# Scratch outputs and waits around the ScalarE sum-of-squares passes in the mix and down-projection phases of the RWKV7/GLA block

A Trainium2 kernel in raw Bass, reviewed for correctness before it was run.

## The reference

~~~python
import jax
import jax.numpy as jnp
from jax import lax
import numpy as np
D_MODEL = 2048
BATCH = 1
SEQ = 256
DEPTH = 1
GRID_W = 64
CTX_LEN = 256
RWKV_HEADS = 16
RWKV_HEAD_DIM = 64
RWKV_WIDTH = RWKV_HEADS * RWKV_HEAD_DIM
DECAY_LORA = 96
ICL_LORA = 96
GATE_LORA = 64
RWKV_GN_EPS = 64e-5
GLA_HEADS = 4
GLA_KEY_DIM = 128
GLA_VAL_DIM = 256
GLA_QK_WIDTH = GLA_HEADS * GLA_KEY_DIM
GLA_V_WIDTH = GLA_HEADS * GLA_VAL_DIM
GLA_GATE_LORA = 16
GLA_TAU = 16.0
GLA_CHUNK = 64
GLA_NORM_EPS = 1e-5
D_FF_RAW = -(-8 * D_MODEL // 3)
D_FF = -(-D_FF_RAW // 256) * 256
NORM_EPS = 1e-6
RWKV_SPLITS = (RWKV_WIDTH, RWKV_WIDTH, RWKV_WIDTH, DECAY_LORA, DECAY_LORA, ICL_LORA, ICL_LORA, GATE_LORA)
GLA_SPLITS = (GLA_QK_WIDTH, GLA_QK_WIDTH, GLA_V_WIDTH, GLA_V_WIDTH, GLA_GATE_LORA, GLA_GATE_LORA)
RWKV_IN = sum(RWKV_SPLITS)
MIX_IN = RWKV_IN + sum(GLA_SPLITS)
N_IN = MIX_IN + 2 * D_MODEL
kernel_name = 'hybrid_rwkv7_gla_gated_dit_block'
def split_cols(p, sizes):
    return jnp.split(p, [int(i) for i in np.cumsum(sizes)[:-1]], axis=-1)
def rms_norm(x, g):
    xf = x.astype(jnp.float32)
    y = xf * lax.rsqrt(jnp.mean(xf * xf, axis=-1, keepdims=True) + NORM_EPS)
    return (y * g).astype(x.dtype)
def modulate(h, shift, scale):
    return h * (1.0 + scale) + shift
def centred_shift_mix(p, mu):
    prev = jnp.pad(p[:, :-1], ((0, 0), (1, 0), (0, 0)))
    nxt = jnp.pad(p[:, 1:], ((0, 0), (0, 1), (0, 0)))
    return p + mu * (0.5 * (prev + nxt) - p)
def to_col_major(t):
    b, n, ch = t.shape
    rows = n // GRID_W
    return t.reshape(b, rows, GRID_W, ch).swapaxes(1, 2).reshape(b, n, ch)
def from_col_major(t):
    b, n, ch = t.shape
    rows = n // GRID_W
    return t.reshape(b, GRID_W, rows, ch).swapaxes(1, 2).reshape(b, n, ch)
def rwkv7_scan(r, w, k, v, kk, a, s0, reverse, want_out):
    xs = tuple(jnp.moveaxis(t, 1, 0) for t in (w, k, v, kk, a))
    if want_out:
        xs = xs + (jnp.moveaxis(r, 1, 0),)
    def step(s, inp):
        w_t, k_t, v_t, kk_t, a_t = inp[:5]
        sa = jnp.einsum('bhvk,bhk->bhv', s, kk_t)
        s = (s * w_t[:, :, None, :] - sa[..., None] * (kk_t * a_t)[:, :, None, :]
             + v_t[..., None] * k_t[:, :, None, :])
        if not want_out:
            return s, None
        return s, jnp.einsum('bhvk,bhk->bhv', s, inp[5])
    s, ys = lax.scan(step, s0, xs, reverse=reverse)
    return s, (jnp.moveaxis(ys, 0, 1) if want_out else None)
def rwkv7_mixer(p, lp, s0_f, s0_b, want_out):
    bsz, n, _ = p.shape
    r, k, v, wd_f, wd_b, ad_f, ad_b, gd = split_cols(p, RWKV_SPLITS)
    def heads(t):
        return t.reshape(bsz, n, RWKV_HEADS, RWKV_HEAD_DIM)
    kk = heads((k * lp['rwkv_k_k']).astype(jnp.float32))
    kk = kk / jnp.maximum(jnp.linalg.norm(kk, axis=-1, keepdims=True), 1e-12)
    rh, vh = heads(r), heads(v)
    y_sum, bonus, states = 0.0, 0.0, []
    for d, (wd, ad, s0) in enumerate(((wd_f, ad_f, s0_f), (wd_b, ad_b, s0_b))):
        w_log = -jax.nn.softplus(-(lp['rwkv_w0'][d] + jnp.tanh(wd) @ lp['rwkv_w2'][d])) - 0.5
        decay = jnp.exp(-jnp.exp(w_log.astype(jnp.float32)))
        a = jax.nn.sigmoid(lp['rwkv_a0'][d] + ad @ lp['rwkv_a2'][d])
        kd = heads(k * (1.0 + (a - 1.0) * lp['rwkv_k_a']))
        s, y = rwkv7_scan(rh, heads(decay), kd, vh, kk, heads(a), s0, d == 1, want_out)
        states.append(s)
        if want_out:
            y_sum = y_sum + y
            bonus = bonus + jnp.sum(rh * kd * lp['rwkv_r_k'], axis=-1, keepdims=True) * vh
    if not want_out:
        return None, states[0], states[1]
    y_sum = y_sum.astype(jnp.float32)
    mean = jnp.mean(y_sum, axis=-1, keepdims=True)
    var = jnp.var(y_sum, axis=-1, keepdims=True)
    gn = ((y_sum - mean) * lax.rsqrt(var + RWKV_GN_EPS)).reshape(bsz, n, RWKV_WIDTH)
    gn = gn * lp['rwkv_ln_g'] + lp['rwkv_ln_b']
    g = jax.nn.sigmoid(gd) @ lp['rwkv_g2']
    return (gn + bonus.reshape(bsz, n, RWKV_WIDTH)) * g, states[0], states[1]
def gla_chunked(q, k, v, log_a, s0, want_out):
    bsz, n, h, _ = k.shape
    dv = v.shape[-1]
    nc = n // GLA_CHUNK
    def to_chunks(t):
        return jnp.moveaxis(t.reshape(bsz, nc, GLA_CHUNK, h, t.shape[-1]), 1, 0).swapaxes(2, 3)
    in_chunk = jnp.tril(jnp.ones((GLA_CHUNK, GLA_CHUNK), dtype=bool))[:, :, None]
    xs = (to_chunks(k), to_chunks(v), to_chunks(log_a))
    if want_out:
        xs = xs + (to_chunks(q),)
    def step(s, inp):
        k_c, v_c, la_c = inp[:3]
        b = jnp.cumsum(la_c.astype(jnp.float32), axis=2)
        b_end = b[:, :, -1:, :]
        s_next = (jnp.exp(b_end)[:, :, 0, :, None] * s
                  + jnp.einsum('bhsd,bhsv->bhdv', k_c * jnp.exp(b_end - b), v_c))
        if not want_out:
            return s_next, None
        q_c = inp[3]
        o_inter = jnp.einsum('bhtd,bhdv->bhtv', q_c * jnp.exp(b), s)
        diff = jnp.where(in_chunk, b[:, :, :, None, :] - b[:, :, None, :, :], -jnp.inf)
        att = jnp.einsum('bhtd,bhsd,bhtsd->bhts', q_c, k_c, jnp.exp(diff))
        return s_next, o_inter + jnp.einsum('bhts,bhsv->bhtv', att, v_c)
    s, o = lax.scan(step, s0, xs)
    if want_out:
        o = jnp.moveaxis(o.swapaxes(2, 3), 0, 1).reshape(bsz, n, h, dv)
    return s, o
def gla_mixer(p, lp, s0_f, s0_b, want_out):
    bsz, n, _ = p.shape
    q, k, v, g, ad_f, ad_b = split_cols(p, GLA_SPLITS)
    def heads(t):
        return t.reshape(bsz, n, GLA_HEADS, -1)
    q = heads(q) * GLA_KEY_DIM ** -0.5
    k, v = heads(k), heads(v)
    la = [heads(jax.nn.log_sigmoid((ad @ lp['gla_alpha_up'][d] + lp['gla_alpha_b'][d]).astype(jnp.float32)) / GLA_TAU)
          for d, ad in enumerate((ad_f, ad_b))]
    def flip(t):
        return jnp.flip(t, axis=1)
    s_f, o_f = gla_chunked(q, k, v, la[0], s0_f, want_out)
    s_b, o_b = gla_chunked(flip(q), flip(k), flip(v), flip(la[1]), s0_b, want_out)
    if not want_out:
        return None, s_f, s_b
    o = (o_f + flip(o_b)).astype(jnp.float32)
    o = o * lax.rsqrt(jnp.mean(o * o, axis=-1, keepdims=True) + GLA_NORM_EPS)
    o = o.reshape(bsz, n, GLA_V_WIDTH) * lp['gla_norm_g']
    return o * jax.nn.silu(g), s_f, s_b
def merge_branches(p_gate, y_a, y_b, lp):
    g_a, g_b = jnp.split(p_gate, 2, axis=-1)
    m = jax.nn.sigmoid(g_a) * (y_a @ lp['w_rwkv_up']) + jax.nn.sigmoid(g_b) * (y_b @ lp['w_gla_up'])
    return m @ lp['w_out']
def swiglu(h, lp):
    return (jax.nn.silu(h @ lp['ffn_w_gate']) * (h @ lp['ffn_w_up'])) @ lp['ffn_w_down']
def trunk_layer(x, ctx, c, c_ctx, lp, last):
    bsz = x.shape[0]
    mod_x = jax.nn.silu(c) @ lp['ada_w'] + lp['ada_b']
    mod_c = jax.nn.silu(c_ctx) @ lp['ada_w'] + lp['ada_b']
    shx1, scx1, gx1, shx2, scx2, gx2 = [t[:, None, :] for t in jnp.split(mod_x, 6, axis=-1)]
    shc1, scc1, gc1, shc2, scc2, gc2 = jnp.split(mod_c, 6, axis=-1)
    hx = modulate(rms_norm(x, lp['norm_pre_mix']), shx1, scx1)
    hc = modulate(rms_norm(ctx, lp['norm_pre_mix']), shc1, scc1)
    px = hx @ lp['w_in']
    pc = hc @ (lp['w_in'][:, :MIX_IN] if last else lp['w_in'])
    zero_r = jnp.zeros((bsz, RWKV_HEADS, RWKV_HEAD_DIM, RWKV_HEAD_DIM), jnp.float32)
    zero_g = jnp.zeros((bsz, GLA_HEADS, GLA_KEY_DIM, GLA_VAL_DIM), jnp.float32)
    yc_a, sr_f, sr_b = rwkv7_mixer(centred_shift_mix(pc[..., :RWKV_IN], lp['shift_mu']), lp, zero_r, zero_r, not last)
    yx_a, _, _ = rwkv7_mixer(centred_shift_mix(px[..., :RWKV_IN], lp['shift_mu']), lp, sr_f, sr_b, True)
    yc_b, sg_f, sg_b = gla_mixer(pc[..., RWKV_IN:MIX_IN], lp, zero_g, zero_g, not last)
    yx_b, _, _ = gla_mixer(to_col_major(px[..., RWKV_IN:MIX_IN]), lp, sg_f, sg_b, True)
    yx_b = from_col_major(yx_b)
    x = x + gx1 * rms_norm(merge_branches(px[..., MIX_IN:], yx_a, yx_b, lp), lp['norm_post_mix'])
    hx = modulate(rms_norm(x, lp['norm_pre_ffn']), shx2, scx2)
    x = x + gx2 * rms_norm(swiglu(hx, lp), lp['norm_post_ffn'])
    if not last:
        ctx = ctx + gc1 * rms_norm(merge_branches(pc[..., MIX_IN:], yc_a, yc_b, lp), lp['norm_post_mix'])
        hc = modulate(rms_norm(ctx, lp['norm_pre_ffn']), shc2, scc2)
        ctx = ctx + gc2 * rms_norm(swiglu(hc, lp), lp['norm_post_ffn'])
    return x, ctx
def setup_inputs(seed: int = 0) -> dict:
    key = jax.random.key(seed)
    ks = jax.random.split(key, 31)
    L, D, W = DEPTH, D_MODEL, RWKV_WIDTH
    def nrm(i, shape, std):
        return std * jax.random.normal(ks[i], shape, jnp.float32)
    def uni(i, shape, lo, hi):
        return jax.random.uniform(ks[i], shape, jnp.float32, lo, hi)
    return {
        'x': nrm(0, (BATCH, SEQ, D), 1.0),
        'c': nrm(1, (BATCH, D), 1.0),
        'ctx': nrm(2, (BATCH, CTX_LEN, D), 1.0),
        'c_ctx': nrm(3, (D,), 1.0),
        'ada_w': nrm(4, (L, D, 6 * D), 0.5 * D ** -0.5),
        'ada_b': nrm(5, (L, 6 * D), 0.02),
        'norm_pre_mix': 1.0 + nrm(6, (L, D), 0.05),
        'norm_post_mix': 1.0 + nrm(7, (L, D), 0.05),
        'norm_pre_ffn': 1.0 + nrm(8, (L, D), 0.05),
        'norm_post_ffn': 1.0 + nrm(9, (L, D), 0.05),
        'w_in': nrm(10, (L, D, N_IN), D ** -0.5),
        'shift_mu': uni(11, (L, RWKV_IN), 0.0, 1.0),
        'rwkv_w0': uni(12, (L, 2, W), -6.0, -1.0),
        'rwkv_w2': nrm(13, (L, 2, DECAY_LORA, W), 0.5 * DECAY_LORA ** -0.5),
        'rwkv_a0': nrm(14, (L, 2, W), 0.1),
        'rwkv_a2': nrm(15, (L, 2, ICL_LORA, W), ICL_LORA ** -0.5),
        'rwkv_g2': nrm(16, (L, GATE_LORA, W), GATE_LORA ** -0.5),
        'rwkv_k_k': 0.85 + nrm(17, (L, W), 0.05),
        'rwkv_k_a': 1.0 + nrm(18, (L, W), 0.05),
        'rwkv_r_k': nrm(19, (L, RWKV_HEADS, RWKV_HEAD_DIM), 0.1),
        'rwkv_ln_g': 1.0 + nrm(20, (L, W), 0.1),
        'rwkv_ln_b': nrm(21, (L, W), 0.02),
        'w_rwkv_up': nrm(22, (L, W, D), W ** -0.5),
        'gla_alpha_up': nrm(23, (L, 2, GLA_GATE_LORA, GLA_QK_WIDTH), 0.5 * GLA_GATE_LORA ** -0.5),
        'gla_alpha_b': uni(24, (L, 2, GLA_QK_WIDTH), 0.0, 4.0),
        'gla_norm_g': 1.0 + nrm(25, (L, GLA_V_WIDTH), 0.1),
        'w_gla_up': nrm(26, (L, GLA_V_WIDTH, D), GLA_V_WIDTH ** -0.5),
        'w_out': nrm(27, (L, D, D), D ** -0.5),
        'ffn_w_gate': nrm(28, (L, D, D_FF), D ** -0.5),
        'ffn_w_up': nrm(29, (L, D, D_FF), D ** -0.5),
        'ffn_w_down': nrm(30, (L, D_FF, D), D_FF ** -0.5),
    }
def reference(x, c, ctx, c_ctx, ada_w, ada_b, norm_pre_mix, norm_post_mix, norm_pre_ffn, norm_post_ffn,
              w_in, shift_mu, rwkv_w0, rwkv_w2, rwkv_a0, rwkv_a2, rwkv_g2, rwkv_k_k, rwkv_k_a, rwkv_r_k,
              rwkv_ln_g, rwkv_ln_b, w_rwkv_up, gla_alpha_up, gla_alpha_b, gla_norm_g, w_gla_up, w_out,
              ffn_w_gate, ffn_w_up, ffn_w_down):
    for i in range(DEPTH):
        lp = {
            'ada_w': ada_w[i], 'ada_b': ada_b[i],
            'norm_pre_mix': norm_pre_mix[i], 'norm_post_mix': norm_post_mix[i],
            'norm_pre_ffn': norm_pre_ffn[i], 'norm_post_ffn': norm_post_ffn[i],
            'w_in': w_in[i], 'shift_mu': shift_mu[i],
            'rwkv_w0': rwkv_w0[i], 'rwkv_w2': rwkv_w2[i], 'rwkv_a0': rwkv_a0[i], 'rwkv_a2': rwkv_a2[i],
            'rwkv_g2': rwkv_g2[i], 'rwkv_k_k': rwkv_k_k[i], 'rwkv_k_a': rwkv_k_a[i], 'rwkv_r_k': rwkv_r_k[i],
            'rwkv_ln_g': rwkv_ln_g[i], 'rwkv_ln_b': rwkv_ln_b[i], 'w_rwkv_up': w_rwkv_up[i],
            'gla_alpha_up': gla_alpha_up[i], 'gla_alpha_b': gla_alpha_b[i], 'gla_norm_g': gla_norm_g[i],
            'w_gla_up': w_gla_up[i], 'w_out': w_out[i],
            'ffn_w_gate': ffn_w_gate[i], 'ffn_w_up': ffn_w_up[i], 'ffn_w_down': ffn_w_down[i],
        }
        x, ctx = trunk_layer(x, ctx, c, c_ctx, lp, i == DEPTH - 1)
    return x
_drawn_inputs = setup_inputs
def setup_inputs(seed=0):
    import zlib
    import numpy as np
    out = dict(_drawn_inputs(seed))
    spreads = {}
    factors = {'norm_post_mix': 3.478,
     'norm_pre_ffn': 2.846,
     'norm_post_ffn': 3.782,
     'rwkv_w2': 6.865,
     'rwkv_a0': 7.985,
     'rwkv_k_k': 3.161,
     'rwkv_k_a': 2.995,
     'rwkv_ln_g': 3.288,
     'rwkv_ln_b': 8.0,
     'gla_alpha_up': 3.468}
    for name, (base, spread) in spreads.items():
        noise = np.random.default_rng([zlib.crc32(name.encode()), seed]).standard_normal(out[name].shape)
        drawn = base * np.exp(spread * noise) if base else spread * noise
        out[name] = jnp.asarray(drawn.astype(out[name].dtype))
    for name, factor in factors.items():
        out[name] = (out[name] * factor).astype(out[name].dtype)
    return out
~~~

## The kernel before

This version failed with a data race:

~~~text
RaceCondition: Single-core race (core 0)
WRITE(o_junk_12696) without proper synchronization with prior op WRITE(o_junk_12696) which is Activation instruction #647, but this WRITE is only synchronized with Activation instructions through #644.
Prior Instruction I-13096 : ACT Activation out=[dt.float32@o_junk_12696_set:[[512, 128], [1, 1]]] in=[dt.float32@ones_set:[[128, 128], [1, 1]], 0, 1, 0] func=ActivationFunctionType.Sqrt 
Current Instruction I-13098 : ACT Activation wait:S[o_out_ready]>=1 out=[dt.float32@o_junk_12696_set:[[512, 128], [1, 512]], dt.float32@o_stat_12703_set:[[20, 128], [1, 1]]] in=[dt.float32@o_out4_set:[[512, 128], [1, 512]], 0, 1, 0] func=ActivationFunctionType.Square  update:S[o_out_squared]++1
~~~

Parts that the change does not touch are left out, as marked.

~~~python
import math
from contextlib import ExitStack
import concourse.bass as bass
from concourse import mybir
D = 2048
SEQ = 256
CTX = 256
GRID_W = 64
GRID_H = SEQ // GRID_W
RH, RD = 16, 64
RW = RH * RD
LORA = 96
GLORA = 64
GH, GK, GV = 4, 128, 256
GQW, GVW = GH * GK, GH * GV
GLR = 16
FF = 5632
P = 128
KT = D // P
TOK = CTX + SEQ
RWKV_IN = 3 * RW + 4 * LORA + GLORA
MIX_IN = RWKV_IN + 2 * GQW + 2 * GVW + 2 * GLR
PAIRS = RW // P
C = 64
NCH = TOK // C
NORM_EPS = 1e-6
GN_EPS = 64e-5
GLA_EPS = 1e-5
GLA_TAU = 16.0
DECAY_TOP = math.exp(-0.5)
REF = DECAY_TOP * C / 2
f32 = mybir.dt.float32
f32r = mybir.dt.float32r
ALU = mybir.AluOpType
ACT = mybir.ActivationFunctionType
PARAM_ROWS = [("norm_pre_mix", KT), ("norm_post_mix", KT), ("norm_pre_ffn", KT), ("norm_post_ffn", KT),
# ... lines 37 to 44 left out
PROWS = -(-_n // P)
T_R, T_K, T_V, T_GQ, T_GK, T_GV, T_GG, T_GATE = 0, 8, 16, 24, 28, 32, 40, 48
T_LORA = 80
N_PX = 86
LORA_COLS = [3 * RW + LORA * n for n in range(5)] + [RWKV_IN + 2 * GQW + 2 * GVW]
RAW = 4
TILE = 2048
KH = 8
LATE = 2 * KT
LATE_N = 6 * KT - LATE
LATE_CW = 2048
LATE_FOLDS = LATE_N * P // LATE_CW
def b32(ap):
    return ap.bitcast(f32)
def hybrid_block(nc, A, out):
    top = ExitStack()
    def dram(name, shape):
        return nc.dram_tensor(name, shape, f32, kind="Internal").ap()
    live = []
    def sem(name):
        live.append(nc.alloc_semaphore(name=name))
        return live[-1]
    def end_phase():
# ... lines 68 to 78 left out
        for s in live:
            nc.release_semaphore(s)
# ... lines 81 to 89 left out
    def alloc(stack, name, shape, dt=f32):
        return stack.enter_context(nc.sbuf_tensor(name, shape, dt))
    def psum(stack, name, cols):
        cols = -(-cols // 512) * 512
        return stack.enter_context(nc.psum_tensor(name, [P, cols], f32))
    with top:
        ident = alloc(top, "ident", [P, P])
        ones = alloc(top, "ones", [P, P])
        head_ones = alloc(top, "head_ones", [P, P])
        prm = alloc(top, "prm", [P, PROWS * P])
# ... lines 100 to 106 left out
        class Raw:
            def __init__(self, stack, tag):
                self.slots = alloc(stack, f"{tag}_w_raw", [P, RAW, TILE])
                self.landed = [nc.alloc_semaphore(name=f"{tag}_w_landed{n}") for n in range(RAW)]
# ... lines 111 to 214 left out
def phase_inputs(nc, A, env):
    alloc, psum, sem, col = (env[k] for k in ("alloc", "psum", "sem", "col"))
    ident, ones, head_ones, prm, modv = (env[k] for k in ("ident", "ones", "head_ones", "prm", "modv"))
    h_hi, h_lo = env["h_hi"], env["h_lo"]
    one_minus_mu, half_mu, one_minus_ka = env["one_minus_mu"], env["half_mu"], env["one_minus_ka"]
# ... lines 220 to 265 left out
    CW = 512
    PANELS = LATE * P // CW
    TILES = 4 * PANELS
    def panel(p):
        return p // 2 + PANELS // 2 * (p % 2)
    with ExitStack() as st:
# ... lines 272 to 294 left out
        with nc.Block() as block:
            @block.gpsimd
            def _(pool):
# ... lines 298 to 306 left out
                make(pool.memset(c_cols[:], 0.0))
                make(pool.memset(ones[:], 1.0))
                make(pool.memset(sel[:], 0.0))
                for g in range(4):
# ... lines 311 to 333 left out
            def _(pe):
# ... lines 335 to 345 left out
                def square_sums(q):
                    pe.wait_ge(s_sq, q + 1)
                    for k in range(4 * q, 4 * q + 4):
                        last = pe.matmul(p_ss[:], ones[:], sq[:, k, :], start=k == 0, stop=k == KT - 1)
                    last.then_inc(s_ss, 1)
                def columns(p):
# ... lines 352 to 381 left out
            def _(act):
# ... lines 383 to 390 left out
                act.wait_ge(s_ssall, 1)
                act.activation(rstd[:], rstd[:], ACT.Sqrt).then_inc(s_std, 1)
                for k in range(KT):
                    if k % 4 == 0:
# ... lines 395 to 475 left out
W_IN_SEGMENTS = [(0, 4, True, T_R), (RW, 8, False, T_K), (RWKV_IN, 2, True, T_GQ),
                 (RWKV_IN + GQW, 6, False, T_GK), (RWKV_IN + 2 * GQW + GVW, 4, True, T_GG)]
GLA_GATES = 16
# ... lines 479 to 658 left out
LATE_STEPS = {0: [(1, 0, 0, cg) for cg in range(2)],
# ... lines 660 to 663 left out
LATE_ORDER = [(k0 + per * i, cg + step * i) for n, seg in enumerate(W_IN_SEGMENTS) for i in range(seg[1] // 2)
# ... lines 665 to 707 left out
class Gates:
    STAGES = 4
    def __init__(self, stack, env, A):
# ... lines 711 to 714 left out
        self.landed = [nc.alloc_semaphore(name=f"gate_w_landed{n}") for n in range(2)]
# ... lines 716 to 756 left out
def phase_rwkv_pre(nc, A, out, env):
# ... lines 758 to 782 left out
    N_ST = 3
    with ExitStack() as st:
# ... lines 785 to 814 left out
        with nc.Block() as block:
# ... lines 816 to 903 left out
            def _(act):
# ... lines 905 to 931 left out
                for j in range(PAIRS):
# ... lines 933 to 948 left out
                    act.wait_ge(s_mx, j + 1)
                    act.activation(nrm[:, b, :], nrm[:, b, :], ACT.Sqrt).then_inc(s_nrm, 1)
                    if j == 0:
                        gates.copy(act, 3)
# ... lines 953 to 1044 left out
def phase_rwkv_scan(nc, A, out, env, y_sum, yb, raw):
# ... lines 1046 to 1048 left out
    GROW = 5
# ... lines 1050 to 1054 left out
    with ExitStack() as st:
# ... lines 1056 to 1082 left out
        S = pair_of("S", [U8, C])
# ... lines 1084 to 1088 left out
        BANK = 512
        STRICT, INCL, LOWER, LEVEL = range(4)
        HEAD = [slice(0, C), slice(C, P)]
# ... lines 1092 to 1115 left out
        LAST = NCH - 1
        HALVES = [(c, d) for c in range(NCH) for d in range(2)]
# ... lines 1118 to 1165 left out
        with nc.Block() as block:
# ... lines 1167 to 1349 left out
            def _(pe):
                pe.wait_ge(sm("init", 0), 16)
                pe.wait_ge(sm("cleared", 0), 2)
                UNITS = [(j, h) for i in range(U8) for j, h in ((i, 0), ((i + U8 // 2) % U8, 1))]
# ... lines 1354 to 1468 left out
GLA_COPY = {4: 6, 8: 8, 13: 10}
def phase_gla(nc, A, out, env):
    alloc, psum, sem, col, px = (env[k] for k in ("alloc", "psum", "sem", "col", "px"))
    ident, ones, yb_d = (env[k] for k in ("ident", "ones", "yb_d"))
    BT = SEQ // P
    LEVELS = 8
    VT = GVW // P
    ORDER = [(l, d) for l in range(LEVELS) for d in range(2)]
    (s_w, s_lx, s_q, s_k, s_v, s_g, s_zero, s_z, s_zc, s_abs, s_exp, s_ln, s_la, s_b, s_qp, s_kp, s_vp, s_vt, s_vtc,
     s_be, s_bx, s_kc, s_kt, s_ktc, s_S, s_Sc, s_qb, s_qbm, s_diff, s_e, s_Q, s_K, s_att, s_sel, s_sel2, s_o, s_oc,
     s_osq, s_oss, s_std, s_sqrt, s_rec, s_sig, s_silu, s_yb1, s_yb, s_st, s_v2, s_mask) = \
        [sem(f"g_{n}") for n in
         ("weights_landed", "lora_landed", "q_landed", "k_landed", "v_landed", "g_landed", "zeroed", "gate_products",
# ... lines 1482 to 1491 left out
    with ExitStack() as st:
# ... lines 1493 to 1506 left out
        B = [alloc(st, f"B{d}", [P, GH, TOK]) for d in range(2)]
        kc = alloc(st, "kc", [P, GH, CTX])
        kct = alloc(st, "kct", [P, GH, BT, P])
        S = [alloc(st, f"g_S{d}", [P, GH, GV]) for d in range(2)]
        qb = [alloc(st, f"qb{d}", [P, GH, SEQ]) for d in range(2)]
        E = alloc(st, "E", [P, 2, GH, SEQ])
        Q = alloc(st, "Q", [P, 2, GH, SEQ])
        K = alloc(st, "K", [P, 2, GH, SEQ])
# ... lines 1515 to 1524 left out
        with nc.Block() as block:
# ... lines 1526 to 1564 left out
            def _(act):
# ... lines 1566 to 1623 left out
                for n in range(VT // 2):
# ... lines 1625 to 1627 left out
                    act.wait_ge(s_oc, n + 1)
                    act.activation(osq[:, 2 * n:2 * n + 2, :], o[:, 2 * n:2 * n + 2, :], ACT.Square).then_inc(s_osq, 1)
                act.wait_ge(s_std, GH)
                act.activation(rec, rec, ACT.Sqrt).then_inc(s_sqrt, 1)
                act.wait_ge(s_g, 16)
                act.activation(vp[:], gr[:], ACT.Sigmoid).then_inc(s_sig, 1)
# ... lines 1634 to 1731 left out
            def _(pe):
# ... lines 1733 to 1816 left out
                for h in range(GH):
                    pe.wait_ge(s_osq, h + 1)
                    for f in range(2):
                        last = pe.matmul(pl[h][:, 0:SEQ], ones[:], osq[:, 2 * h + f, :], start=f == 0, stop=f == 1)
                    last.then_inc(s_oss, 1)
                pe.wait_ge(s_oc, VT // 2)
                gates.multiply(pe, 112 + 7 * len(ORDER), 32)
def weights(t):
    return t[0, :, :].rearrange("(k p) n -> p k n", p=P)
def two_banks(p, part):
    return p[:].rearrange("p (f a t) -> p f a t", f=2, a=2)[:, :, part]
T_MERGE, T_OUT, T_UP = 2 * D * RW // (P * TILE), D * D // (P * TILE), 2 * D * FF // (P * TILE)
def first_merge(A):
    return [weights(A["w_gla_up"])[:, :, 256 * n:256 * n + 256] for n in range(RAW)], (KH, 256)
def first_ffn_up(A):
    w = [weights(A[n]) for n in ("ffn_w_gate", "ffn_w_up")]
    return [w[n // 2][:, KH * (n % 2):KH * (n % 2 + 1), 0:256] for n in range(RAW)], (KH, 256)
def first_ffn_down(A):
    w = weights(A["ffn_w_down"])
    return [w[:, n:n + 1, :] for n in range(RAW)], (1, TILE)
def phase_mix(nc, A, out, env, y, ya, yb, m, h2, hid, slots, raw, place):
    psum, sem, Ring, col, ident, ones = (env[k] for k in ("psum", "sem", "Ring", "col", "ident", "ones"))
    tile_no, bodies, mm_wide, modv, px = (env[k] for k in ("tile_no", "bodies", "mm_wide", "modv", "px"))
    post_d, head_ones, x1_d, row_d = (env[k] for k in ("post_d", "head_ones", "x1_d", "row_d"))
    s_pin, s_mean, s_cen, s_sq, s_var, s_ve, s_sqrt, s_rec, s_spread, s_gn, s_aff, s_b, s_y, s_pick = \
        [sem(f"b_{n}") for n in ("post_landed", "means", "centred", "squared", "variances", "variances_copied", "std",
                                 "rstd", "rstd_spread", "normed", "affine", "bonus_added", "y_ready", "picks_landed")]
    s_yahi, s_yalo = [sem(f"b_{n}") for n in ("rwkv_hi", "rwkv_lo")]
    s_g = [sem(f"m_gates_landed{g}") for g in range(2)]
    s_sig, s_low, s_sum, s_gated, s_m, s_hi, s_lo = (sem(f"m_{n}") for n in (
        "sigmoid", "low_half_copied", "summed", "gated", "merged", "hi", "lo"))
    s_gcol, s_gcst, s_row, s_x, s_o, s_osq, s_og, s_ms_sum, s_ms, s_std, s_r, s_x1, s_x1sq, s_diag, s_T, s_hb, s_hhi, s_hlo, \
        s_st = (sem(f"o_{n}") for n in (
            "gain_columns", "gain_rows_stored", "gain_row_landed", "x_landed", "out_ready", "out_squared", "out_gained",
            "squares_added", "mean_squares", "std", "rstd", "x1_ready", "x1_squared", "diagonals", "h_transposed", "h_ready", "h_hi",
            "h_lo", "x1_stored"))
    s_flow, s_gate, s_fsig, s_a, s_up, s_fb, s_fhi, s_flo = (sem(f"f_{n}") for n in (
        "low_half_copied", "gate_summed", "sigmoid", "silu", "up_summed", "hidden", "hi", "lo"))
    wa, wb, wo = weights(A["w_rwkv_up"]), weights(A["w_gla_up"]), weights(A["w_out"])
    wg, wu = weights(A["ffn_w_gate"]), weights(A["ffn_w_up"])
    NT = KT // 2
    NU = FF // 512
    CH = PAIRS // 2
    HD = 2 * PAIRS
    m_lo_ring = place("m_w_lo", 32, [P, RAW, TILE], f32r)
    sq = place("b_sq", 80, [P, PAIRS, SEQ])
    post = place("b_post", 88, [P, 2 * PAIRS, SEQ])
    gated = place("m_gated", 104, [P, KT, SEQ])
    low = place("m_low", 120, [P, 2, SEQ])
    gate = place("m_gate", 122, [P, 2, 2, SEQ])
    work = place("m_work", 126, [P, 2, 2, SEQ])
    row = place("o_gain_row", 64, [P, D])
    og = place("o_gained", 72, [P, 4, 512])
    f_hi = place("f_w_hi", 90, [P, 2, TILE], f32r)
    f_lo = place("f_w_lo", 106, [P, 2, TILE], f32r)
    sig = place("f_sig", 122, [P, 2, SEQ])
    up = place("f_up", 124, [P, 2, SEQ])
    half = place("f_low", 126, [P, 2, 2, SEQ])
    stage = place("f_stage", 130, [P, 2, SEQ])
    x = place("o_x", 132, [P, 2, D])
    hb = place("o_h", 148, [P, 2, 2, SEQ])
    junk = place("o_junk", 152, [P, 512])
    diag = place("o_diag", 154, [P, 2, P])
    spread = place("b_spread", 64, [P, PAIRS, P])
    pick = place("b_pick", 68, [P, PAIRS, HD])
    rs = place("b_rstd", 130, [P, SEQ])
    gcol = place("o_gain_cols", 155, [P, 2, KT])
    gain = place("o_gain", 155.125, [P, KT])
    stat = place("o_stat", 81, [P, 4, 5])
    with ExitStack() as st:
        ring = Ring(st, "m", raw, 0, parts=(slots, m_lo_ring))
        fring = Ring(st, "f", raw, T_MERGE + T_OUT, split=2, parts=(f_hi, f_lo))
        with ExitStack() as st_p:
            pp = [psum(st_p, f"m_up{g}", 1024) for g in range(2)]
            pm = [psum(st_p, f"pm{n}", 512) for n in range(CH)]
        with ExitStack() as st_p:
            banks = [psum(st_p, f"o_out{n}", 512) for n in range(8)]
            po = banks[4:] + banks[:4]
        with ExitStack() as st_p:
            pT = [psum(st_p, f"o_turned{n}", 512) for n in range(8)][4:]
        pf = [[psum(st, f"pf_{g}{b}", 1024) for b in range(2)] for g in range(2)]
        def two(t, n):
            return t[:, 2 * n:2 * n + 2, :].rearrange("p f t -> p (f t)")
        with nc.Block() as block:
            @block.sync
            def _(sp):
                def load_gate(t):
                    if t >= 2:
                        sp.wait_ge(s_gated, t - 1)
                    at = T_GATE + (KT if t < NT else 0) + 2 * (t % NT)
                    sp.dma_start(gate[:, t % 2], px[at:at + 2, :, CTX:].rearrange("f p t -> p f t"))\
                      .then_inc(s_g[t % 2], 16)
                sp.dma_start(pick[:], A["head_pick"]).then_inc(s_pick, 16)
                sp.dma_start(spread[0:HD], A["head_spread"]).then_inc(s_pick, 16)
                sp.dma_start(post[:], post_d).then_inc(s_pin, 16)
                load_gate(0)
                load_gate(1)
                sp.wait_ge(s_gcol, 2)
                sp.dma_start(row_d.rearrange("v (k p) -> p v k", p=P), gcol[:], allow_slow_non_contiguous=True)\
                 .then_inc(s_gcst, 16)
                for t in range(RAW, 2 * NT):
                    w = wb if t < NT else wa
                    ring.load(sp, w[:, :, 256 * (t % NT):256 * (t % NT) + 256], t, t, (KH, 256))
                    load_gate(t - 2)
                for t in range(2 * NT, 2 * NT + KT):
                    k = t - 2 * NT
                    ring.load(sp, wo[:, k:k + 1, :], t, t, (1, TILE))
                    if k < 2:
                        load_gate(2 * NT - 2 + k)
                    if k == 6:
                        sp.wait_ge(ring.used, 2 * NT)
                        sp.wait_ge(s_yalo, CH)
                        sp.wait_ge(s_gcst, 16)
                        sp.dma_start(row[:], row_d[0:1, :].broadcast_to([P, D])).then_inc(s_row, 16)
                        sp.dma_start(x[:], A["x"][0].rearrange("(b p) d -> p b d", p=P)).then_inc(s_x, 16)
                ring.prefetch(sp, T_MERGE + T_OUT, *first_ffn_up(A))
                sp.wait_ge(s_x1, 8)
                sp.dma_start(x1_d, x[:]).then_inc(s_st, 16)
                def body(i):
                    for n in range(8):
                        w = (wg, wu)[n // 2 % 2]
                        fring.load(sp, w[:, KH * (n % 2):KH * (n % 2 + 1), bass.ds(i * 512 + 256 * (n // 4), 256)], n,
                                   tile_no(i, 8, n), (KH, 256))
                bodies(sp, NU, body, True)
                fring.prefetch(sp, T_UP, *first_ffn_down(A))
                sp.wait_ge(s_st, 16)
            @block.scalar
            def _(act):
                def low_half(t):
                    act.wait_ge(ring.used, t + 1)
                    if t:
                        act.wait_ge(s_sum, t)
                    act.activation(low[:], two_banks(pp[t % 2], 1), ACT.Copy).then_inc(s_low, 1)
                def sigmoid(t):
                    act.wait_ge(s_g[t % 2], 16 * (t // 2 + 1))
                    act.activation(gate[:, t % 2], gate[:, t % 2], ACT.Sigmoid).then_inc(s_sig, 1)
                def affine(c):
                    act.wait_ge(s_gn, c + 1)
                    for f in range(2 * c, 2 * c + 2):
                        act.activation(y[:, f, :], y[:, f, :], ACT.Identity, bias=col("rwkv_ln_b", f),
                                       scale=col("rwkv_ln_g", f)).then_inc(s_aff, 1)
                def ya_hi(c):
                    act.wait_ge(s_y, c + 1)
                    act.activation(two(ya[:, 0], c), two(y, c), ACT.Copy).then_inc(s_yahi, 1)
                def m_hi(n):
                    act.wait_ge(s_m, n + 1)
                    act.activation(m[:, 0, 2 * n:2 * n + 2, :], work[:, n % 2], ACT.Copy).then_inc(s_hi, 1)
                ring.split_hi(act, 0, 0)
                ring.split_hi(act, 1, 1)
                for c in range(CH):
                    act.wait_ge(s_cen, c + 1)
                    act.activation(two(sq, c), two(y, c), ACT.Square).then_inc(s_sq, 1)
                ring.split_hi(act, 2, 2)
                ring.split_hi(act, 3, 3)
                low_half(0)
                act.wait_ge(s_ve, 1)
                act.activation(rs[0:HD], rs[0:HD], ACT.Sqrt).then_inc(s_sqrt, 1)
                sigmoid(0)
                for t in range(2, 2 * NT):
                    if t > 2:
                        ring.split_hi(act, t + 1, t + 1)
                    if t == 8:
                        ya_hi(3)
                    low_half(t - 1)
                    sigmoid(t - 1)
                    if 3 <= t < 7:
                        affine(t - 3)
                    if 5 <= t < 7:
                        ya_hi(t - 5)
                    if t == 7:
                        ya_hi(2)
                    if t >= NT + 2:
                        m_hi(t - NT - 2)
                ring.split_hi(act, 2 * NT + 1, 2 * NT + 1)
                low_half(2 * NT - 1)
                sigmoid(2 * NT - 1)
                m_hi(NT - 2)
                m_hi(NT - 1)
                for t in range(2 * NT + 2, 2 * NT + KT):
                    ring.split_hi(act, t, t)
                fring.split_hi(act, 0, 0)
                fring.split_hi(act, 1, 1)
                act.activation(junk[:, 0:1], ones[:, 0:1], ACT.Sqrt)
                def std(n):
                    act.wait_ge(s_ms, n + 1)
                    act.activation(stat[:, n, 4:5], stat[:, n, 4:5], ACT.Sqrt).then_inc(s_std, 1)
                for b in range(2):
                    for n in range(4 * b, 4 * b + 4):
                        act.wait_ge(s_o, n + 1)
                        act.activation(junk[:], po[n][:], ACT.Square, accum_out=stat[:, b, n % 4:n % 4 + 1])\
                           .then_inc(s_osq, 1)
                    std(b)
                for b in range(2):
                    for n in range(4 * b, 4 * b + 4):
                        act.wait_ge(s_x1, n + 1)
                        act.activation(junk[:], x[:, b, 512 * (n % 4):512 * (n % 4) + 512], ACT.Square,
                                       accum_out=stat[:, 2 + b, n % 4:n % 4 + 1]).then_inc(s_x1sq, 1)
                    std(2 + b)
                for p in range(KT // 2):
                    act.wait_ge(s_hb, 2 * p + 2)
                    act.activation(h2[:, 0, 2 * p:2 * p + 2, :], hb[:, p % 2], ACT.Copy).then_inc(s_hhi, 1)
                def gate_sigmoid(n):
                    act.wait_ge(s_gate, n + 1)
                    if not isinstance(n, int) or n:
                        act.wait_ge(s_a, n)
                    act.activation(sig[:], stage[:], ACT.Sigmoid).then_inc(s_fsig, 1)
                def hid_hi(n, at):
                    act.wait_ge(s_fb, n + 1)
                    act.activation(hid[:, 0, bass.ds(at, 2), :], stage[:], ACT.Copy).then_inc(s_fhi, 1)
                def body(i):
                    for g in range(2):
                        first = isinstance(i, int) and i == 0 and g == 0
                        for n in range(4 * g, 4 * g + 4):
                            if not (first and n < 2):
                                fring.split_hi(act, n, tile_no(i, 8, n))
                            if n % 4 == 1 and not first:
                                gate_sigmoid(i * 2 + (g - 1))
                            if n % 4 == 2 and not first:
                                hid_hi(i * 2 + (g - 1), i * 4 + (2 * g - 2))
                bodies(act, NU, body, True)
                gate_sigmoid(2 * NU - 1)
                hid_hi(2 * NU - 1, 4 * NU - 2)
            @block.gpsimd
            def _(pool):
                def add_post(c):
                    pool.wait_ge(s_aff, 2 * c + 2)
                    pool.tensor_tensor(two(y, c), two(y, c), two(post, c), ALU.add).then_inc(s_b, 1)
                    pool.wait_ge(s_b, c + 1)
                    pool.tensor_tensor(two(y, c), two(y, c), two(post, CH + c), ALU.mult).then_inc(s_y, 1)
                pool.wait_ge(s_pin, 16)
                for c in range(CH):
                    add_post(c)
            @block.vector
            def _(dve):
                for v, (n, name) in enumerate(((2, "norm_post_mix"), (5, "norm_post_ffn"))):
                    dve.tensor_tensor(gcol[:, v], modv[:, n * KT:n * KT + KT, 0], col(name, 0, KT), ALU.mult)\
                       .then_inc(s_gcol, 1)
                dve.scalar_tensor_tensor(out=gain[:], in0=modv[:, 4 * KT:5 * KT, 0], scalar=1.0,
                                         in1=col("norm_pre_ffn", 0, KT), op0=ALU.add, op1=ALU.mult)\
                   .then_inc(s_gcol, 1)
                def gate_b(t):
                    at = slice(2 * t, 2 * t + 2)
                    dve.wait_ge(s_low, t + 1)
                    dve.tensor_tensor(gated[:, at, :], two_banks(pp[t % 2], 0), low[:], ALU.add).then_inc(s_sum, 1)
                    dve.wait_ge(s_sum, t + 1)
                    dve.wait_ge(s_sig, t + 1)
                    dve.tensor_tensor(gated[:, at, :], gated[:, at, :], gate[:, t % 2], ALU.mult).then_inc(s_gated, 1)
                def gate_a(n):
                    t = NT + n
                    dve.wait_ge(s_low, t + 1)
                    dve.tensor_tensor(work[:, n % 2], two_banks(pp[t % 2], 0), low[:], ALU.add).then_inc(s_sum, 1)
                    dve.wait_ge(s_sum, t + 1)
                    dve.wait_ge(s_sig, t + 1)
                    dve.tensor_tensor(work[:, n % 2], work[:, n % 2], gate[:, t % 2], ALU.mult).then_inc(s_gated, 1)
                    dve.wait_ge(s_gated, t + 1)
                    dve.tensor_tensor(work[:, n % 2], work[:, n % 2], gated[:, 2 * n:2 * n + 2, :], ALU.add)\
                       .then_inc(s_m, 1)
                def m_lo(n):
                    dve.wait_ge(s_hi, n + 1)
# ... lines 2076 to 2135 left out
                for b in range(2):
                    for n in range(4 * b, 4 * b + 4):
                        dve.wait_ge(s_osq, n + 1)
                        dve.tensor_tensor(og[:, n % 4, :], po[n][:], row[:, 512 * (n % 4):512 * (n % 4) + 512], ALU.mult)\
                           .then_inc(s_og, 1)
                    mean_square(b, s_osq, 4 * b + 4)
                    rstd(b)
                    dve.wait_ge(s_og, 4 * b + 4)
# ... lines 2144 to 2147 left out
                for b in range(2):
                    mean_square(2 + b, s_x1sq, 4 * b + 4)
                    rstd(2 + b)
                    dve.tensor_scalar(diag[:, b, :], ident[:], stat[:, 2 + b, 4:5], None, ALU.mult).then_inc(s_diag, 1)
# ... lines 2152 to 2263 left out
                    if k < KT - 1:
                        last.then_inc(ring.used, 1)
                for k in range(KT):
                    out_step(k)
                def turn(p):
                    if p >= 4:
                        pe.wait_ge(s_hb, 2 * p - 6)
                    for f in range(2):
                        k = 2 * p + f
                        for b in range(2):
                            at = f * SEQ + b * P
                            last = pe.matmul(pT[p % 4][:, at:at + P], x[:, b, k * P:(k + 1) * P], diag[:, b, :],
                                             start=True, stop=True)
                    last.then_inc(s_T, 1)
                def ffn(g, b, n, f, k):
                    at = slice((k % KH) * 256 + f * P, (k % KH) * 256 + (f + 1) * P)
                    return mm_wide(pe, pf[g][b][:, 512 * f:512 * f + 512], fring.hi[:, n % fring.S, at],
                                   fring.lo[:, n % fring.S, at], h2, k, k == 0, k == KT - 1)
                pe.wait_ge(s_diag, 2)
                turn(0)
                turn(1)
                for p in range(KT // 2):
                    n = p // 4
                    if p % 4 == 0:
                        fring.wait_split(pe, n, n)
                    pe.wait_ge(s_hlo, p + 1)
                    for k in (2 * p, 2 * p + 1):
                        for f in range(2):
                            last = ffn(0, 0, n, f, k)
                    if p % 4 == 3:
                        last.then_inc(fring.used, 1)
                    if p + 2 < KT // 2:
                        turn(p + 2)
                def body(i):
                    for g in range(2):
                        start = isinstance(i, int) and i == 0
                        if not start:
                            pe.wait_ge(s_up, i * 2 + (g - 1))
                        for b in range(2):
                            if start and g == 0 and b == 0:
                                continue
                            for q in range(2):
                                n = 4 * g + 2 * b + q
                                fring.wait_split(pe, n, tile_no(i, 8, n))
                                for f in range(2):
                                    for k in range(KH):
                                        last = ffn(g, b, n, f, KH * q + k)
                                last.then_inc(fring.used, 1)
                bodies(pe, NU, body, True)
def phase_down(nc, A, out, env, hid, slots, raw, place):
    psum, sem, Ring, x1_d, row_d, ones = (env[k] for k in ("psum", "sem", "Ring", "x1_d", "row_d", "ones"))
    s_x, s_row, s_o, s_osq, s_og, s_sum, s_ms, s_std, s_r, s_x2, s_st = (sem(f"d_{n}") for n in (
        "x1_landed", "gain_row_landed", "out_ready", "out_squared", "out_gained", "squares_added", "mean_squares", "std",
        "rstd", "x2_ready", "stored"))
    w = weights(A["ffn_w_down"])
    N = FF // P
    d_lo = place("d_w_lo", 88, [P, RAW, TILE], f32r)
    x = place("d_x", 120, [P, 2, D])
    row = place("d_gain_row", 136, [P, D])
    og = place("d_gained", 144, [P, 4, 512])
    junk = place("d_junk", 152, [P, 512])
    with ExitStack() as st:
        stat = place("d_stat", 154.25, [P, 2, 5])
        ring = Ring(st, "d", raw, T_MERGE + T_OUT + T_UP, parts=(slots, d_lo))
        po = [psum(st, f"d_out{n}", 512) for n in range(8)]
        def cols(n):
            return slice(512 * (n % 4), 512 * (n % 4) + 512)
        with nc.Block() as block:
            @block.sync
            def _(sp):
                for t in range(N):
                    ring.load(sp, w[:, t:t + 1, :], t, t, (1, TILE))
                    if t == RAW:
                        sp.dma_start(row[:], row_d[1:2, :].broadcast_to([P, D])).then_inc(s_row, 16)
                        sp.dma_start(x[:], x1_d).then_inc(s_x, 16)
                for n in range(8):
                    sp.wait_ge(s_x2, n + 1)
                    sp.dma_start(out[0, (n // 4) * P:(n // 4 + 1) * P, cols(n)], x[:, n // 4, cols(n)]).then_inc(s_st, 16)
                sp.wait_ge(s_st, 16 * 8)
            @block.scalar
            def _(act):
                for t in range(N):
                    ring.split_hi(act, t, t)
                act.activation(junk[:, 0:1], ones[:, 0:1], ACT.Sqrt)
                for b in range(2):
                    for n in range(4 * b, 4 * b + 4):
                        act.wait_ge(s_o, n + 1)
                        act.activation(junk[:], po[n][:], ACT.Square, accum_out=stat[:, b, n % 4:n % 4 + 1])\
                           .then_inc(s_osq, 1)
                    act.wait_ge(s_ms, b + 1)
                    act.activation(stat[:, b, 4:5], stat[:, b, 4:5], ACT.Sqrt).then_inc(s_std, 1)
            @block.vector
            def _(dve):
                for t in range(N):
                    ring.split_lo(dve, t, t)
                dve.wait_ge(s_row, 16)
                dve.wait_ge(s_x, 16)
                for b in range(2):
                    for n in range(4 * b, 4 * b + 4):
                        dve.wait_ge(s_osq, n + 1)
                        dve.tensor_tensor(og[:, n % 4, :], po[n][:], row[:, cols(n)], ALU.mult).then_inc(s_og, 1)
                    dve.tensor_reduce(stat[:, b, 4:5], stat[:, b, 0:4], mybir.AxisListType.X, ALU.add).then_inc(s_sum, 1)
                    dve.wait_ge(s_sum, b + 1)
                    dve.tensor_scalar(stat[:, b, 4:5], stat[:, b, 4:5], 1.0 / D, NORM_EPS, ALU.mult, ALU.add)\
                       .then_inc(s_ms, 1)
                    dve.wait_ge(s_std, b + 1)
                    dve.reciprocal(stat[:, b, 4:5], stat[:, b, 4:5]).then_inc(s_r, 1)
                    dve.wait_ge(s_r, b + 1)
                    dve.wait_ge(s_og, 4 * b + 4)
                    for n in range(4 * b, 4 * b + 4):
                        dve.scalar_tensor_tensor(out=x[:, b, cols(n)], in0=og[:, n % 4, :], scalar=stat[:, b, 4:5],
                                                 in1=x[:, b, cols(n)], op0=ALU.mult, op1=ALU.add).then_inc(s_x2, 1)
            @block.tensor
            def _(pe):
                for t in range(N):
                    ring.wait_split(pe, t, t)
                    s = t % RAW
                    def product(b, c, part, low, first=False, stop=False):
                        v = ring.lo if low else ring.hi
                        return pe.matmul(po[4 * b + c][:], hid[:, part, t, b * P:(b + 1) * P],
                                         v[:, s, 512 * c:512 * c + 512], start=first, stop=stop)
                    for b in range(2):
                        if t == N - 1:
                            for c in range(4):
                                product(b, c, 0, False)
                                product(b, c, 1, False)
                                product(b, c, 0, True, stop=True).then_inc(s_o, 1)
                            continue
                        for c in range(4):
                            product(b, c, 0, False, first=t == 0)
                        for c in range(4):
                            product(b, c, 1, False)
                        for c in range(4):
                            last = product(b, c, 0, True)
                    if t < N - 1:
                        last.then_inc(ring.used, 1)
def phase_tail(nc, A, out, env):
    alloc, end_phase = env["alloc"], env["end_phase"]
    with ExitStack() as st_h2:
        h2 = alloc(st_h2, "h2", [P, 2, KT, SEQ], f32r)
        raw = env["Raw"](st_h2, "t")
        base = -(-nc.sbuf_base // 32) * 32
        def place(name, kb, shape, dt=f32):
            return nc.alloc_sbuf_tensor_at(name, shape, dt, offset=base + int(1024 * kb))
        slots = h2[:].rearrange("p a k t -> p (a k t)").rearrange("p (s n) -> p s n", s=RAW)
        y = place("b_y", 131, [P, PAIRS, SEQ])
        yb = place("yb", 139, [P, 2, PAIRS, SEQ], f32r)
        phase_rwkv_scan(nc, A, out, env, y, yb, raw)
        end_phase()
        m = place("m", 0, [P, 2, KT, SEQ], f32r)
        ya = place("ya", 64, [P, 2, PAIRS, SEQ], f32r)
# ... lines 2415 to 2448 left out
_INS = ["x", "c", "ctx", "c_ctx", "ada_w", "ada_b", "norm_pre_mix", "norm_post_mix", "norm_pre_ffn", "norm_post_ffn",
# ... lines 2450 to 2452 left out
def kernel(**inputs):
# ... lines 2454 to 2458 left out
    for name in _INS:
        a = np.ascontiguousarray(inputs[name])
        arrays[f"in_{name}"] = a
        A[name] = nc.dram_tensor(f"in_{name}", a.shape, mybir.dt.from_np(a.dtype), kind="ExternalInput").ap()
    for name, a in consts().items():
        arrays[name] = a
        A[name] = nc.dram_tensor(name, a.shape, f32, kind="ExternalInput").ap()
    out = nc.dram_tensor("out_0", (1, SEQ, D), f32, kind="ExternalOutput").ap()
# ... lines 2467 to 2470 left out
~~~

## The change

Both output norms square a result on ScalarE with `accum_out`, so the full elementwise result goes to a scratch tile that nobody reads. The change gives the early `Sqrt`, which brings in its activation table ahead of need, its own one-column tile `first_std` in each phase. It also makes every `Square` wait for the one before it through `s_osq` or `s_x1sq`, so successive writes of `junk` are ordered by a semaphore.

~~~diff
--- before.py
+++ after.py
@@ -1882,8 +1882,9 @@
     rs = place("b_rstd", 130, [P, SEQ])
     gcol = place("o_gain_cols", 155, [P, 2, KT])
     gain = place("o_gain", 155.125, [P, KT])
     stat = place("o_stat", 81, [P, 4, 5])
+    first_std = place("o_first_std", 81.5, [P, 1])
     with ExitStack() as st:
         ring = Ring(st, "m", raw, 0, parts=(slots, m_lo_ring))
         fring = Ring(st, "f", raw, T_MERGE + T_OUT, split=2, parts=(f_hi, f_lo))
         with ExitStack() as st_p:
@@ -1995,21 +1996,26 @@
                 for t in range(2 * NT + 2, 2 * NT + KT):
                     ring.split_hi(act, t, t)
                 fring.split_hi(act, 0, 0)
                 fring.split_hi(act, 1, 1)
-                act.activation(junk[:, 0:1], ones[:, 0:1], ACT.Sqrt)
+                act.activation(first_std[:], ones[:, 0:1], ACT.Sqrt)
                 def std(n):
                     act.wait_ge(s_ms, n + 1)
                     act.activation(stat[:, n, 4:5], stat[:, n, 4:5], ACT.Sqrt).then_inc(s_std, 1)
                 for b in range(2):
                     for n in range(4 * b, 4 * b + 4):
                         act.wait_ge(s_o, n + 1)
+                        if n:
+                            act.wait_ge(s_osq, n)
                         act.activation(junk[:], po[n][:], ACT.Square, accum_out=stat[:, b, n % 4:n % 4 + 1])\
                            .then_inc(s_osq, 1)
                     std(b)
                 for b in range(2):
                     for n in range(4 * b, 4 * b + 4):
                         act.wait_ge(s_x1, n + 1)
+                        act.wait_ge(s_osq, 8)
+                        if n:
+                            act.wait_ge(s_x1sq, n)
                         act.activation(junk[:], x[:, b, 512 * (n % 4):512 * (n % 4) + 512], ACT.Square,
                                        accum_out=stat[:, 2 + b, n % 4:n % 4 + 1]).then_inc(s_x1sq, 1)
                     std(2 + b)
                 for p in range(KT // 2):
@@ -2323,8 +2329,9 @@
     og = place("d_gained", 144, [P, 4, 512])
     junk = place("d_junk", 152, [P, 512])
     with ExitStack() as st:
         stat = place("d_stat", 154.25, [P, 2, 5])
+        first_std = place("d_first_std", 154.5, [P, 1])
         ring = Ring(st, "d", raw, T_MERGE + T_OUT + T_UP, parts=(slots, d_lo))
         po = [psum(st, f"d_out{n}", 512) for n in range(8)]
         def cols(n):
             return slice(512 * (n % 4), 512 * (n % 4) + 512)
@@ -2343,12 +2350,14 @@
             @block.scalar
             def _(act):
                 for t in range(N):
                     ring.split_hi(act, t, t)
-                act.activation(junk[:, 0:1], ones[:, 0:1], ACT.Sqrt)
+                act.activation(first_std[:], ones[:, 0:1], ACT.Sqrt)
                 for b in range(2):
                     for n in range(4 * b, 4 * b + 4):
                         act.wait_ge(s_o, n + 1)
+                        if n:
+                            act.wait_ge(s_osq, n)
                         act.activation(junk[:], po[n][:], ACT.Square, accum_out=stat[:, b, n % 4:n % 4 + 1])\
                            .then_inc(s_osq, 1)
                     act.wait_ge(s_ms, b + 1)
                     act.activation(stat[:, b, 4:5], stat[:, b, 4:5], ACT.Sqrt).then_inc(s_std, 1)
~~~

## The check

The check is the build for the chip, then a run in the instruction-level simulator with its race detector on. The run must end, and the outputs must be finite and agree with the reference within bounds. The ways it can end:

A. it passes
B. a data race: two accesses to the same memory (SBUF, PSUM or DRAM) that nothing orders, a PSUM bank conflict among them
C. a semaphore race: a wait that different increments can meet, or an increment or clear that is not ordered with a wait and can change what the wait sees
D. deadlock or hang: instructions wait on each other for ever, whether the build finds the cycle, the simulator stops, or the run times out
E. NaN or inf turns up in an output or on the way
F. wrong values: finite, but they differ from the reference by more than the check allows
G. a read of memory that was never written or still holds another tile's data, or an access out of bounds
H. the build refuses the kernel: no space, an operand or instruction that the hardware rules do not allow, or a check of the builder such as low-precision accumulation
I. the chip stops the program with an error

## The review, before the run

The reported race was two ScalarE writes of `junk` with nothing between them. The detector therefore wants a semaphore even between two writes of one engine such as ScalarE.

**Writes of `junk`, mix phase.**
- The table-loading `Sqrt` now writes `first_std`.
- Square n of the first loop waits `s_osq >= n`, which is the completion of Square n-1. Square 0 has no earlier `junk` writer.
- The second loop waits `s_osq >= 8`, then `s_x1sq >= n`. At b=1, n=4 that is `s_x1sq >= 4`, already posted by n=3.
- All 16 writes form one chain.

**Writes of `junk`, down phase.** The chain of eight is the same, through `act.wait_ge(s_osq, n)`. It crosses from b=0 to b=1 correctly.

**Placement of `first_std`.**
- In mix, `stat` is 20 floats at 81 KB and ends 80 bytes later; `first_std` is at 81.5 KB, with no overlap.
- Both lie inside `sq` (80 to 88 KB). ScalarE wrote `sq` and TensorE read it for the variances. ScalarE passed `act.wait_ge(s_ve, 1)` long before, which orders both.
- `og` ends at 80 KB and `post` starts at 88 KB.
- `hid` appears to cover 0 to 88 KB, since `d_lo` starts at 88. Its low half reaches 81.5 KB only at tile 37. VectorE would write that after many waits on later ScalarE increments.
- In down, `stat` is 40 bytes at 154.25 KB and `first_std` is at 154.5 KB. `junk` ends at 154 KB. The mix phase's `diag` lay there, but `d_stat` already reused that space.
- Neither tile is read, so uninitialised data is not an issue.

**Deadlock.**
- ScalarE's new waits are on its own earlier increments, so they cannot close a cycle.
- `std(0)` needs `s_ms >= 1`, which needs `s_osq >= 4`, all posted before it. `std(1)` needs `s_osq >= 8`.
- `std(2)` and `std(3)` need `s_x1sq` 4 and 8, which need `s_x1` up to 8. VectorE gives those before its second loop.

**Semaphore counts.** `s_osq` and `s_x1sq` are raised only by ScalarE, in order, to 8 each. No wait can be met by a different engine's increment.

**PSUM.**
- VectorE reads `po[n]` only after `s_osq >= n + 1`, so it never shares a bank with the Square in flight.
- `turn` writes banks 4 to 7, the old `po[0:4]`, after `pe.wait_ge(s_diag, 2)`, which follows all reads of them. From p=4 on it waits `s_hb >= 2p - 6`, exactly the pair that used the bank before.
- In unit 0, `pf[1][0]` takes banks 4 and 5. TensorE has by then waited `s_hlo >= 8`, so every turned tile should have been read.

**`h2` and the weight slots.** These share memory. The h2 writes wait on `s_hb`, which follows the turns and the last output products.

**Numerics and shapes.** Accumulated columns, mean, `Sqrt` and `reciprocal` are unchanged. The gains use modulation groups 2, 4 and 5 as the reference does.

**Least trusted place.** It is `og`. For b=1, `dve.tensor_tensor(og[:, n % 4, :], ...)` overwrites what VectorE's own scalar_tensor_tensor read for b=0, in the down phase with no wait on `s_x2`. This is a write after a read on one in-order engine. The earlier write of the same bytes is ordered by `dve.wait_ge(s_og, 4 * b + 4)`. It is a fault only if the detector also demands a semaphore for that case.

A second concern is that the earlier run stopped at the first Square. The turned h, the feed-forward and the down phase of this version have therefore not been shown to run clean, and parts of VectorE's program are not visible.

Chances: A 65%, B 20%, C 2%, D 3%, E 1%, F 5%, G 2%, H 2%, I 0%.

Forecast: A

## The result

The version failed with a data race.

~~~text
RaceCondition: Single-core race (core 0)
WRITE(o_gained_12687) without proper synchronization with prior op READ(o_gained_12687) which is DVE instruction #938, but this WRITE is only synchronized with DVE instructions through #937.
Prior Instruction I-13538 : DVE TensorScalarPtr wait:S[o_out_gained]>=4 out=[dt.float32@o_x_12694_set:[[4096, 128], [1, 512]]] in=[dt.float32@o_gained_12687_set:[[2048, 128], [1, 512]], dt.float32@o_stat_12703_set+4:[[20, 128], [1, 1]], dt.float32@o_x_12694_set:[[4096, 128], [1, 512]]] op0=AluOpType.mult reverse0=False op1=AluOpType.add reverse1=False apply_transpose=False is_tensor_scalar_addr=False is_scalar_tensor_tensor=True is_tensor_tensor_scan=False negate_second_output=False  update:S[o_x1_ready]++1
Current Instruction I-13543 : DVE TensorTensor wait:S[o_out_squared]>=5 out=[dt.float32@o_gained_12687_set:[[2048, 128], [1, 512]]] in=[dt.float32@o_out0_set:[[512, 128], [1, 512]], dt.float32@o_gain_row_12686_set:[[2048, 128], [1, 512]]] op=AluOpType.mult  update:S[o_out_gained]++1
~~~

## The repair

A later version passed the same check. Against the failing version:

~~~diff
--- before.py
+++ after.py
@@ -2136,18 +2136,20 @@
                 def rstd(n):
                     dve.wait_ge(s_std, n + 1)
                     dve.reciprocal(stat[:, n, 4:5], stat[:, n, 4:5]).then_inc(s_r, 1)
                     dve.wait_ge(s_r, n + 1)
                 dve.wait_ge(s_row, 16)
                 dve.wait_ge(s_x, 16)
                 for b in range(2):
                     for n in range(4 * b, 4 * b + 4):
                         dve.wait_ge(s_osq, n + 1)
+                        if b:
+                            dve.wait_ge(s_x1, n - 3)
                         dve.tensor_tensor(og[:, n % 4, :], po[n][:], row[:, 512 * (n % 4):512 * (n % 4) + 512], ALU.mult)\
                            .then_inc(s_og, 1)
                     mean_square(b, s_osq, 4 * b + 4)
                     rstd(b)
                     dve.wait_ge(s_og, 4 * b + 4)
                     for n in range(4 * b, 4 * b + 4):
                         at = slice(512 * (n % 4), 512 * (n % 4) + 512)
                         dve.scalar_tensor_tensor(out=x[:, b, at], in0=og[:, n % 4, :], scalar=stat[:, b, 4:5],
                                                  in1=x[:, b, at], op0=ALU.mult, op1=ALU.add).then_inc(s_x1, 1)
@@ -2364,18 +2366,20 @@
             @block.vector
             def _(dve):
                 for t in range(N):
                     ring.split_lo(dve, t, t)
                 dve.wait_ge(s_row, 16)
                 dve.wait_ge(s_x, 16)
                 for b in range(2):
                     for n in range(4 * b, 4 * b + 4):
                         dve.wait_ge(s_osq, n + 1)
+                        if b:
+                            dve.wait_ge(s_x2, n - 3)
                         dve.tensor_tensor(og[:, n % 4, :], po[n][:], row[:, cols(n)], ALU.mult).then_inc(s_og, 1)
                     dve.tensor_reduce(stat[:, b, 4:5], stat[:, b, 0:4], mybir.AxisListType.X, ALU.add).then_inc(s_sum, 1)
                     dve.wait_ge(s_sum, b + 1)
                     dve.tensor_scalar(stat[:, b, 4:5], stat[:, b, 4:5], 1.0 / D, NORM_EPS, ALU.mult, ALU.add)\
                        .then_inc(s_ms, 1)
                     dve.wait_ge(s_std, b + 1)
                     dve.reciprocal(stat[:, b, 4:5], stat[:, b, 4:5]).then_inc(s_r, 1)
                     dve.wait_ge(s_r, b + 1)
                     dve.wait_ge(s_og, 4 * b + 4)
~~~

## Which parts matter

Each of these was run through the same check:

- only the part of the repair at lines 2145 to 2145 (from `dve.tensor_tensor(og[:, n % 4, :], po[n][:], row[:, 512 * (n % 4):512 `) of the failing version: failed with a data race ("RaceCondition: Single-core race (core 0) / WRITE(d_gained_15409) without proper synchronization with prior op READ(d_gained_15409) which is DVE instruction #1276, but this WRITE is only synchronized with DVE instructions through #1275. / Prior Instruction I-15780 : DVE TensorScalarPtr wait:S[d_out_gained]>=4 out=[dt.float32@d_x_15407_set:[[4096, 128], [1, 512]]] in=[dt.float32@d_gained_15409_set:[[2048, 128], [1, 512]], dt.float32@d_stat_15411_set+4:[[10, 128], [1, 1]], dt.float32@d_x_15407_set:[[4096, 128], [1, 512]]] op0=AluOpType.mult reverse0=False o")
- only the part of the repair at lines 2373 to 2373 (from `dve.tensor_tensor(og[:, n % 4, :], po[n][:], row[:, cols(n)], ALU.mult`) of the failing version: failed with a data race, as before

## Why

**The fault.** It lies in VectorE's use of `og`, which the change did not touch. `og` has four slots, `[P, 4, 512]`, and both values of `b` go through them with the index `n % 4`. For each `b`, VectorE writes the slots with

`dve.tensor_tensor(og[:, n % 4, :], po[n][:], row[:, 512 * (n % 4):512 * (n % 4) + 512], ALU.mult)`

and later reads them with the `scalar_tensor_tensor` that takes `in0=og[:, n % 4, :]` and posts `s_x1`. At b=1 the write lands on a slot read at b=0, and nothing waits for that read.

**Reading the message.**
- The prior instruction reads `o_gained` at its base, so slot 0, and takes its scalar at `o_stat` offset 4, which is `stat[:, 0, 4:5]`. It carries `wait:S[o_out_gained]>=4`, which is `dve.wait_ge(s_og, 4 * b + 4)` at b=0. It is therefore the update for n=0.
- The current instruction waits `o_out_squared >= 5`, which is `s_osq >= n + 1` at n=4. Its input is `o_out0`: `po = banks[4:] + banks[:4]`, so `po[4]` is `banks[0]`. It writes slot 0 again.

**Why nothing covers the read.**
- VectorE's last waits on its own work before that point are `dve.wait_ge(s_r, n + 1)` in `rstd(0)` and the wait on `s_og`. Both concern instructions before the four updates.
- `s_osq >= 5` comes from ScalarE. On the way to Square 4, ScalarE has passed `std(0)`, which waited on `s_ms`. VectorE posted that before the updates as well.
- `s_x1` is the only semaphore the updates post. ScalarE first waits on it in its second loop, after all eight first Squares, and `sp.wait_ge(s_x1, 8)` does not gate VectorE.

So VectorE is known to be complete only up to the instruction before the read: #937 against #938. VectorE's program order did not count for the detector here, for a write after a read, as ScalarE's did not in the earlier message for two writes.

**Why it appears now.** The earlier version stopped on `junk` at ScalarE's first Square. With that ordered, the run reached the older fault.

**The repair.** In the mix phase, `dve.wait_ge(s_x1, n - 3)` under `if b:` asks for 1, 2, 3, 4 at n=4 to 7. `s_x1` rises by one per update in order, so each value means that the update which read slot `n % 4` has completed. All four were issued earlier in VectorE's order, so the wait cannot deadlock. In the down phase, `dve.wait_ge(s_x2, n - 3)` does the same for that phase's `og`.

**What the runs of parts decide.** The mix wait alone moves the race to `d_gained`, in the same form. The down wait alone fails with a data race as before. Both waits are needed, one per phase, and together they are the whole repair. The waits supply the missing order and do not hide the accesses from the check.

**The original change.** The passing version keeps the `first_std` tiles and the `s_osq` and `s_x1sq` waits, and no later report names `junk`. They have nothing to do with the `og` fault. Which of them are individually needed was not run.

**Not settled.** No output of the failing version is shown, so whether any value was ever wrong is unknown. Giving `og` eight slots would also avoid the reuse; that was not run, and space for it was not checked.

## On a chip

Probably only the checker objects: three other updates stand between the read of slot 0 and its overwrite, and for every slot three VectorE instructions stand between the read and the overwrite. The Trainium skill's page "VectorE: DVE Perf Modes" says that the next op waits for the pipe to empty but that an op which is not held starts earlier, and by its model these ops, whose operands all start at partition 0, are not held. The stale data it measured on one engine are reads after writes, which one intervening op removes. It gives no measurement of a write after a read, and no chip run is shown, so the judgement rests on the spacing.

## The review in hindsight

The review named the cause and chose another letter. Under its least trusted place it said that `og` for b=1 "overwrites what VectorE's own scalar_tensor_tensor read for b=0, in the down phase with no wait on `s_x2`". That describes the down-phase race, and the same pattern fired first in the mix phase, whose update lines were among those left out.

The step that went wrong was the discount: "This is a write after a read on one in-order engine", counted as a fault only "if the detector also demands a semaphore for that case". Queue order was taken as probably enough without a check.

The evidence against that was the earlier tool message, two ScalarE writes reported in program order. The review had drawn the rule from it: "The detector therefore wants a semaphore even between two writes of one engine such as ScalarE." Carried over to a write after a read, that rule made B the likelier letter, since the printed down-phase loop contains no wait that covers the read.

Its findings on `junk`, the semaphore counts and deadlock agree with the runs.

## What to carry to other kernels

When the race detector has rejected two accesses of one engine in program order, suspect every other pair of conflicting accesses to the same memory on one engine, writes after reads included. (TensorE's matmuls that accumulate into one bank pass here with no wait between them.) For a scratch tile with fewer slots than trips, find the wait or explicit drain that covers the last reader of the slot (here a wait on the semaphore that this reader posts), even when reader and writer share an engine. A run that stops at a race says nothing of the code it had not reached, so look for the same pattern further on and in sibling phases: here each of two phases needed its own wait.
